# A change to a kernel

A Trainium2 kernel in raw Bass. Each change is traced through the code before it is run; then its result is given, and at the end why.

## The inputs

From the reference program:

~~~python
D_MODEL = 1024
BATCH = 1
SEQ = 512
DEPTH = 1
D_RNN = 1280
RNN_BLOCKS = 10
RNN_BW = D_RNN // RNN_BLOCKS
CONV_W = 4
LRU_C = 8.0
N_HEADS = 8
HEAD_DIM = 128
D_ATT = N_HEADS * HEAD_DIM
KV_RANK = 256
IDX_HEADS = 8
IDX_DIM = 64
TOPK_MAX = 256
Q_BLOCK = 128
IDX_SCALE = IDX_DIM ** -0.5 * IDX_HEADS ** -0.5
ATT_SCALE = HEAD_DIM ** -0.5
N_GROUPS = 4
EXP_PER_GROUP = 8
N_EXPERTS = N_GROUPS * EXP_PER_GROUP
TOP_K_INNER = 2
D_EXPERT = 512
MOE_BLOCK = 128
N_BRANCH = 2
EPS = 1e-6
SPLITS = (D_RNN, D_RNN, D_ATT, KV_RANK, IDX_HEADS * IDX_DIM, IDX_DIM, IDX_HEADS, N_BRANCH * D_MODEL)
D_IN = sum(SPLITS)
DEPTH_2 = 2
GRID_W = 64
NA_HEADS = 8
NA_HEAD_DIM = 64
NA_WIDTH = NA_HEADS * NA_HEAD_DIM
NA_WIN_ROWS = 8
NA_WIN_COLS = 16
NA_COL_BLOCK = NA_WIN_COLS
NA_KEY_COL_BLOCK = 2 * NA_WIN_COLS
DIFF_HEADS = 4
DIFF_HEAD_DIM = 64
DIFF_QK_WIDTH = DIFF_HEADS * 2 * DIFF_HEAD_DIM
DIFF_V_WIDTH = DIFF_HEADS * 2 * DIFF_HEAD_DIM
MLA_HEADS = 8
MLA_NOPE_DIM = 64
MLA_V_DIM = 64
def setup_inputs(seed=0):
    out = dict(first_inputs(seed))
    for name, value in second_inputs(seed + 1).items():
        if name != "x":
            out[name + "_2"] = value
    return out
def setup_inputs(seed=0):
    import zlib
    import numpy as np
    out = dict(_drawn_inputs(seed))
    spreads = {}
    factors = {'b_mod': 3.206,
     'norm1_g': 5.235,
     'conv_b': 6.79,
     'b_rg_a': 8.0,
     'b_rg_x': 8.0,
     'kv_norm_g': 8.0,
     'norm2_g': 7.306,
     'b_group': 7.373,
     'b_expert': 8.0,
     'final_g': 5.48,
     'b_gate_2': 8.0,
     'na_rpb_2': 8.0,
     'diff_lambda_2': 6.224,
     'diff_subln_g_2': 8.0,
     'mla_q_norm_g_2': 8.0,
     'mla_kv_norm_g_2': 8.0,
     'w_mla_qb_2': 5.013,
     'w_mla_kvb_2': 2.988}
    for name, (base, spread) in spreads.items():
        noise = np.random.default_rng([zlib.crc32(name.encode()), seed]).standard_normal(out[name].shape)
        drawn = base * np.exp(spread * noise) if base else spread * noise
        out[name] = __import__('jax').numpy.asarray(drawn.astype(out[name].dtype))
    for name, factor in factors.items():
        out[name] = (out[name] * factor).astype(out[name].dtype)
    return out
~~~

## The kernel

This version passes the check below. Parts that the changes do not touch are left out, as marked.

~~~python
from contextlib import ExitStack
import math
import numpy as np
import concourse.bass as bass
from concourse import mybir
P = 128
SEQ = 512
D = 1024
DC = D // P
NQB = SEQ // P
D_RNN = 1280
RC = D_RNN // P
CONV_W = 4
LRU_C = 8.0
HEADS = 8
KV_RANK = 256
KVC = KV_RANK // P
# ... lines 18 to 33 left out
D_FF = 2816
FFC = D_FF // P
# ... lines 36 to 40 left out
MQ_RANK = 384
MQC = MQ_RANK // P
MLA_QK = 96
NA_SCALE = 64 ** -0.5
DIFF_SCALE = 64 ** -0.5
MLA_SCALE = MLA_QK ** -0.5
NA_KEYS = [(0, 2), (0, 3), (1, 4), (2, 4)]
EARLY = 3
MIXED = ((("o", 0), ("g", 0)), (("o", 1), ("g", 1)), (("o", 2), ("o", 3)), (("o", 4), ("g", 2)), (("o", 5), ("o", 6)), (("o", 7),))
CHUNKS = 16
# ... lines 51 to 53 left out
MOD_SLOTS = 4 * D // P // 2
MG_SLOTS = 2 * D * D // (CHUNKS * P * P)
# ... lines 56 to 66 left out
def stream_plan():
    gates = [(f"{name}{m}", n * CHUNKS) for m in range(MG_SLOTS) for name, n in (("mg", 1), ("mod", MOD_SLOTS // MG_SLOTS))]
# ... lines 69 to 110 left out
class Bank:
    def __init__(self, ps, banks, full, free):
        self.ps, self.banks, self.full, self.free = ps, banks, full, free
        self.made, self.took = 0, 0
    def claim(self, pe):
        if self.made >= 2:
            pe.wait_ge(self.free, self.made - 1)
        b = self.banks[self.made % 2]
        self.made += 1
        return self.ps[:, b, :]
    def take(self, eng):
        b = self.banks[self.took % 2]
        self.took += 1
        eng.wait_ge(self.full, self.took)
        return self.ps[:, b, :]
def build(nc, xT, crow, wmod, wfirst, wlayers, consts, vectors, brow, lamv, rpb, w13, w2, out):
# ... lines 127 to 138 left out
    with ExitStack() as ctx:
# ... lines 140 to 157 left out
        ident, ones = K("ident"), K("ones")
# ... lines 159 to 171 left out
        negmax, rsum, rinv = sm(8), sm(8), sm(8)
# ... lines 173 to 195 left out
        PT = at("PT", 169, [P, NQB, SEQ])
        Bb = at("Bb", 177, [P, SEQ])
        Pb = at("Pb", 183, [P, 3, SEQ])
# ... lines 199 to 218 left out
        v2 = at("v2", 112, [P, NQB, SEQ])
        near = at("near", 120, [P, 2, 10 * P])
        rp = at("rp", 130, [P, 2, 3 * P])
        P2 = at("P2", 137, [P, 4, SEQ])
        PT2 = at("PT2", 145, [P, NQB, SEQ])
        PT2s = [PT2, at("PT2b", 181, [P, NQB, SEQ])]
        o2 = at("o2", 153, [P, 4, SEQ])
# ... lines 226 to 233 left out
        ml_gate = [sg[:, 0, :], sg[:, 1, :], sg3[:], P2[:, 3, :], sqb[:, 0, :], sqb[:, 1, :], acc[:], K("dist")[:, 0:SEQ]]
        cq = at("cq", 137, [P, MQC, SEQ])
        ckv2 = at("ckv2", 143, [P, KVC, SEQ])
# ... lines 237 to 240 left out
        vM = at("vM", 128, [P, NQB, SEQ])
# ... lines 242 to 248 left out
        g_hi = at("g_hi", 96, [P, FFC, SEQ], F32R)
        g_lo = at("g_lo", 140, [P, FFC, SEQ], F32R)
        g_f = at("g_f", 140, [P, FFC, SEQ])
# ... lines 252 to 261 left out
        A = Bank(ps, (0, 1), sem("a_full"), sem("a_free"))
        B = Bank(ps, (2, 3), sem("b_full"), sem("b_free"))
        dve_step, pool_step = sem("dve_step"), sem("pool_step")
# ... lines 265 to 275 left out
        sc_rdy, mx_rdy, exp_done, p_norm, turned, pt_rdy, att_rdy = (
            sem(n) for n in ("sc_rdy", "mx_rdy", "exp_done", "p_norm", "turned", "pt_rdy", "att_rdy"))
# ... lines 278 to 287 left out
        mixed_rows, h2_rdy, b1_rdy, summed, centered, x_rdy = (sem(n) for n in (
            "mixed_rows", "h2_rdy", "b1_rdy", "summed", "centered", "x_rdy"))
# ... lines 290 to 296 left out
        cnt = {"hi": 0, "t_a": 0, "t_d": 0, "sq_a": 0, "sq_d": 0, "sq_p": 0, "nv_a": 0, "nv_d": 0, "nv_p": 0, "dv": 0, "av": 0, "pv": 0}
        plan = {"at": -1, "owed": 0, "mod": 0}
        def after(eng, ins, s, key):
            ins.then_inc(s, 1)
            cnt[key] += 1
            eng.wait_ge(s, cnt[key])
        def chunk(pe, c, n=1):
            slot = c // CHUNKS
            if slot != plan["at"]:
                assert not plan["owed"]
# ... lines 307 to 313 left out
                if q is None:
# ... lines 315 to 318 left out
        def views(c, n=1):
            slot, o = c // CHUNKS, (c % CHUNKS) * P
            q = split_no(slot)
            if q is None:
# ... lines 323 to 328 left out
        def tile(pe, bank, c0, rhs, nk, m=P, wait=None):
            for k in range(nk):
                w = chunk(pe, c0 + k)
                if wait is not None:
                    wait(k)
                ins = pe.matmul(bank, w[:, 0:m], rhs[:, k, :], start=(k == 0), stop=(k == nk - 1))
                if k < nk - 1:
                    said(ins)
            return ins
        def tile3(pe, bank, c0, hi, lo, nk, m=P, wait=None):
            for k in range(nk):
                wh, wl = chunk(pe, c0 + k)
                if wait is not None:
                    wait(k)
                said(pe.matmul(bank, wh[:, 0:m], hi[:, k, :], start=(k == 0), stop=False))
                pe.matmul(bank, wh[:, 0:m], lo[:, k, :], start=False, stop=False)
                ins = pe.matmul(bank, wl[:, 0:m], hi[:, k, :], start=False, stop=(k == nk - 1))
            return ins
        def squares_pe(pe, n):
# ... lines 348 to 350 left out
            for s in range(NQB):
                ins = pe.matmul(b[:, s:s + 1], acc[:, s * P:(s + 1) * P], ones[:, 0:1], start=True, stop=True)
# ... lines 353 to 363 left out
        def squares(act, X, n, wait=None):
            for c in range(n):
                if wait is not None:
# ... lines 367 to 372 left out
        def weights_hi(act, c, ahead=2):
# ... lines 374 to 376 left out
            while cnt["hi"] < min(upto, len(split)) and split[cnt["hi"]] < min(slot + SLOTS - 1, end):
                q, g = cnt["hi"], split[cnt["hi"]]
# ... lines 379 to 381 left out
                act.activation(w_hi[:, q % HI_SLOTS, :], wring[:, g % SLOTS, :], ACT.Copy).then_inc(hi_rdy, 1)
                cnt["hi"] += 1
        def weights_lo(pool, slot):
            q = split_no(slot)
            if q is not None:
# ... lines 387 to 389 left out
        def norm_hi(act, b):
            for c in range(DC):
                cnt["t_a"] += 1
                act.wait_ge(t_rdy, cnt["t_a"])
                act.activation(x_hi[:, c, :], x_lo_f[b[1]][:, c, :], ACT.Identity, bias=b[0][:, c:c + 1]).then_inc(y_hi_rdy, 1)
# ... lines 395 to 409 left out
        def inverse_root(dve, width, eps):
            b = B.take(dve)
            dve.tensor_scalar(n_var, b[:, 0:NQB], 1.0 / width, eps, ALU.mult, ALU.add).then_inc(B.free, 1)
            dve.wait_ge(B.free, B.took)
            dve.reciprocal(n_rec, n_var).then_inc(norm_var, 1)
            cnt["nv_d"] += 1
            dve.wait_ge(norm_rstd, cnt["nv_d"])
            after(dve, dve.tensor_tensor(n_var, n_var, n_inv, ALU.mult), dve_step, "dstep")
            after(dve, dve.tensor_tensor(n_var, n_var, n_inv, ALU.mult), dve_step, "dstep")
            after(dve, dve.tensor_scalar(n_var, n_var, -0.5, 1.5, ALU.mult, ALU.add), dve_step, "dstep")
            dve.tensor_tensor(n_inv, n_inv, n_var, ALU.mult).then_inc(inv_rdy, 1)
        def spread(dve):
            dve.tensor_copy(rstd, B.take(dve)).then_inc(B.free, 1)
            dve.wait_ge(B.free, B.took)
# ... lines 424 to 429 left out
        def add_up(dve, X, c):
            dve.tensor_tensor(acc[:], X[:, 0, :] if c == 1 else acc[:], X[:, c, :], ALU.add).then_inc(summed, 1)
            cnt["sum"] = cnt.get("sum", 0) + 1
            dve.wait_ge(summed, cnt["sum"])
        def center(dve, X):
            b = B.take(dve)
            dve.tensor_scalar(acc[:], b, 1.0 / D, None, ALU.mult).then_inc(B.free, 1)
            dve.wait_ge(B.free, B.took)
# ... lines 438 to 441 left out
        def mean_pe(pe):
            cnt["sum_p"] = cnt.get("sum_p", 0) + DC - 1
            pe.wait_ge(summed, cnt["sum_p"])
            pe.matmul(B.claim(pe), ones, acc[:], start=True, stop=True).then_inc(B.full, 1)
        def normed(dve, X, Y, g, b, turn=False):
            sum_squares(dve, DC)
            inverse_var(dve, D, LN_EPS)
            for c in range(DC):
                after(dve, dve.scalar_tensor_tensor(out=X[:, c, :], in0=X[:, c, :], scalar=g[:, c:c + 1], in1=rstd,
                                                    op0=ALU.mult, op1=ALU.mult), dve_step, "dstep")
# ... lines 452 to 460 left out
        def scale_split(dve, X, to, g, b, rdy, turn=False):
# ... lines 462 to 466 left out
            for c in range(DC):
                y = x_lo_f[to][:, c, :]
                ins = dve.scalar_tensor_tensor(out=X[:, c, :] if turn else y, in0=X[:, c, :], scalar=g[:, c:c + 1], in1=rstd, op0=ALU.mult, op1=ALU.mult)
                if turn:
                    after(dve, ins, dve_step, "dstep")
# ... lines 472 to 486 left out
        A_ATT = A_ROWS = RC + 2 * RC + KVC + 4 + 1 + 1 + RC + 2 * DC + HEADS + HEADS + 2 * NQB + HEADS
        def woven(pe, c0, x, tiles, start, units):
            state = {}
            def fill(i):
                t, u = divmod(i - start, units)
# ... lines 492 to 495 left out
                n = DC // units
# ... lines 497 to 501 left out
                if u == units - 1:
                    ins.then_inc(A.full, 1)
            return fill
        def units_pe(pe, units, ready, Pb=Pb, fill=None):
            U = len(units)
            for i in range(U + 3):
                if i < U:
                    u = units[i]
                    k = cnt["pv"] + i
                    ready(i)
                    if k >= 2:
                        pe.wait_ge(exp_done, k - 1)
                    ins = pe.matmul(ps[:, 4 + k % 2, 0:u["nk"] * P], u["q"], u["k"], start=True, stop=True)
                    ins.then_inc(sc_rdy, 1)
                if fill is not None:
                    fill(i)
# ... lines 518 to 524 stand in the diff
                        ins = pe.transpose(ps[:, 6 + k % 2, j * P:(j + 1) * P], Pb[:, k % 3, j * P:(j + 1) * P], ident)
                    ins.then_inc(turned, 1)
                if i >= 3 and "sum" in units[i - 3]:
                    pe.wait_ge(pt_rdy, cnt["pv"] + i - 2)
                    units[i - 3]["sum"](pe)
            cnt["pv"] += U
        def units_dve(dve, units, Pb=Pb):
            U = len(units)
            def norm(i):
                k = cnt["dv2"] + i
                n = units[i]["nk"] * P
# ... lines 536 to 541 stand in the diff
                dve.wait_ge(sc_rdy, k + 1)
                s = ps[:, 4 + k % 2, 0:n]
                m = negmax[:, k % 4:k % 4 + 1]
                if "bias" in u:
                    b = u["bias"](dve)
                    if k >= 2:
                        dve.wait_ge(exp_done, k - 1)
                    after(dve, dve.scalar_tensor_tensor(out=Lb[:, k % 2, 0:n], in0=s, scalar=u["scale"], in1=b,
                                                        op0=ALU.mult, op1=ALU.add), dve_step, "dstep")
                    dve.reduce_max(m, Lb[:, k % 2, 0:n], AX_X, negate=True).then_inc(mx_rdy, 1)
# ... lines 552 to 568 stand in the diff
                    k = cnt["av2"] + i
                    n = u["nk"] * P
                    act.wait_ge(mx_rdy, k + 1)
# ... lines 572 to 579 stand in the diff
                    u = units[i - 2]
                    k = cnt["av2"] + i - 2
                    act.wait_ge(turned, k + 1)
                    t = ps[:, 6 + k % 2, 0:u["nk"] * P].rearrange("p (j q) -> p j q", q=P)
                    act.activation(PTs[u["h"] % len(PTs)][:, 0:u["nk"], u["qb"] * P:(u["qb"] + 1) * P], t, ACT.Copy).then_inc(pt_rdy, 1)
                if len(PTs) == 2:
                    finished(i)
                if between is not None:
                    between(i)
            cnt["av2"] += U
        cnt.update({"dv2": 0, "av2": 0, "dstep": 0, "astep": 0, "pfix": 0})
        def na_units():
            units, i0 = [], 0
# ... lines 593 to 610 stand in the diff
            cnt["near"] = cnt.get("near", 0) + 1
            dve.wait_ge(near_rdy, cnt["near"])
        def mla_units():
            units = []
# ... lines 615 to 627 stand in the diff
        pair_banks = ((4, 5), (2, 3))
        dsa = []
        for h in range(HEADS):
            for qb in range(NQB):
                dsa.append({"nk": qb + 1, "qb": qb, "h": h, "scale": DSA_SCALE,
                            "q": qT[:, h, qb * P:(qb + 1) * P], "k": kT[:, h, 0:(qb + 1) * P]})
                def bias(dve, h=h, qb=qb):
# ... lines 635 to 637 left out
                    after(dve, dve.scalar_tensor_tensor(
                        out=Bb[:, 0:n], in0=d, scalar=-(2.0 ** (-8.0 * (h + 1) / HEADS)),
                        in1=sel[:, o:o + qb + 1, :].rearrange("p j q -> p (j q)"), op0=ALU.mult, op1=ALU.add),
                        dve_step, "dstep")
                    return Bb[:, 0:n]
                dsa[-1]["bias"] = bias
            def total(pe, h=h):
                b = A.claim(pe)
                for j in range(NQB):
                    ins = pe.matmul(b[:, j * P:SEQ], vS[:, j, h * P:(h + 1) * P], PT[:, j, j * P:SEQ],
# ... lines 648 to 652 left out
        def layer_pe(pe, l):
# ... lines 654 to 658 left out
            def values(c0, wait=None):
                for j in range(NQB):
                    b = A.claim(pe)
                    for k in range(DC):
# ... lines 663 to 669 left out
                        if j == 0 and wait is not None:
                            wait(k)
                        xh, xl = (x[:, k, j * P:(j + 1) * P] for x in xa)
                        said(pe.matmul(b, xh, wh, start=(k == 0), stop=False))
                        pe.matmul(b, xh, wl, start=False, stop=False)
                        ins = pe.matmul(b, xl, wh, start=False, stop=(k == DC - 1))
                    ins.then_inc(A.full, 1)
# ... lines 677 to 682 stand in the diff
            values(base["df_v"])
            def turn(perm, m, n=P):
                pe.wait_ge(A.free, m)
                pe.matmul(B.claim(pe)[0:n, :], perm[0:n, 0:n], raw[0:n, (cnt["rp"]) % 2, :], start=True, stop=True).then_inc(B.full, 1)
                cnt["rp"] += 1
            for m in range(8):
                tile3(pe, A.claim(pe), base["df_qk"] + m * DC, *xa, DC).then_inc(A.full, 1)
                if m >= 1:
                    turn(K("perm_d"), A.made - 1)
            turn(K("perm_d"), A.made)
            pe.wait_ge(B.free, B.made)
            pe.wait_ge(roped, l * 16 + 8)
            U = len(pairs)
            fill = woven(pe, base["df_g"], xa, DC, 1, 2)
            for i in range(U + 3):
                if i < U:
                    h, qb = pairs[i]
                    k = l * U + i
# ... lines 701 to 707 left out
                if 2 <= i < U + 2:
                    k = l * U + i - 2
# ... lines 710 to 712 left out
                    for j in range(NQB):
                        ins = pe.transpose(ps[:, 6 + k % 2, j * P:(j + 1) * P], P2[:, 2 * (k % 2), j * P:(j + 1) * P], ident)
                    ins.then_inc(pair_turned, 1)
                if i >= 3 and pairs[i - 3][1] == NQB - 1:
                    h = pairs[i - 3][0]
                    pe.wait_ge(pair_pt, l * U + i - 2)
                    b = A.claim(pe)
                    for j in range(NQB):
                        ins = pe.matmul(b, v2[:, j, h * P:(h + 1) * P], PT2s[h % 2][:, j, :], start=(j == 0), stop=(j == NQB - 1))
                    ins.then_inc(A.full, 1)
            for m in range(MQC + KVC):
# ... lines 724 to 729 left out
            kr_copied = A.made
            for n, step in enumerate(MIXED):
# ... lines 732 to 736 left out
                if n in (1, 3):
                    squares_pe(pe, (MQC, KVC)[n // 2])
# ... lines 739 to 742 left out
            pe.wait_ge(lat_rdy, (l + 1) * (MQC + KVC))
            for h in range(HEADS):
                tile(pe, A.claim(pe)[0:MLA_QK, :], base["qb"] + h * MQC, cq, MQC, MLA_QK).then_inc(A.full, 1)
                if h >= 1:
                    turn(K("perm_m"), A.made - 1, MLA_QK)
            turn(K("perm_m"), A.made, MLA_QK)
            for h in range(0, HEADS, 2):
                tile(pe, A.claim(pe), base["kvb_k"] + (h // 2) * KVC, ckv2, KVC).then_inc(A.full, 1)
            for s_ in range(NQB):
                b = A.claim(pe)
                for k in range(KVC):
                    ins = pe.matmul(b, ckv2[:, k, s_ * P:(s_ + 1) * P], chunk(pe, base["kvb_v"] + 4 * k, 4), start=(k == 0), stop=(k == KVC - 1))
                    if k < KVC - 1:
                        said(ins)
# ... lines 757 to 762 stand in the diff
                out_tile(base["ml_o"] + 4 * m, 2, m)
            pe.wait_ge(merged_rdy, (l + 1) * 3 * DC)
            for m in range(DC):
# ... lines 766 to 768 left out
            for m in range(FFC):
# ... lines 770 to 772 left out
            for m in range(DC):
                tile3(pe, B.claim(pe), base["ffn_out"] + m * FFC, g_hi, g_lo, FFC,
                     wait=(lambda k: pe.wait_ge(hid_rdy, l * FFC + k + 1)) if m == 0 else None).then_inc(B.full, 1)
            mean_pe(pe)
            norm_pe(pe, DC)
        def layer_act(act, l):
            def copy(to, n=P):
                act.activation(to, A.take(act)[0:n, :], ACT.Copy).then_inc(A.free, 1)
            base = {name: end1 + l * size2 + c for name, c in two.items()}
            def gate(to, branch, m):
                act.activation(to, A.take(act), ACT.Tanh, scale=0.5, bias=half_b[l][:, branch * DC + m:branch * DC + m + 1]).then_inc(A.free, 1)
            def na_gates(i):
                if i >= 6 and i % 4 == 2:
                    gate(uT[:, (i - 6) // 4, :], 0, (i - 6) // 4)
            def na_weights(i):
# ... lines 788 to 792 left out
            def ml_gates(i):
                if 10 <= i <= 26 and i % 4 == 2:
                    gate(ml_gate[i // 4 + 1], 2, i // 4 + 1)
            def ml_weights(i):
                if i in (9, 17, 25):
                    weights_hi(act, base["ml_g"] + (i // 8 - 1) * CHUNKS)
            for j in range(NA_TILES):
                weights_hi(act, end1 + l * size2 + two["na_v"] + (CHUNKS if j == NA_TILES - 1 else 0))
                copy(v2[:, j, :])
# ... lines 802 to 811 stand in the diff
                weights_hi(act, end1 + l * size2 + two["df_v"] + (CHUNKS if s_ == NQB - 1 else 0))
                copy(v2[:, s_, :])
            for m in range(8):
# ... lines 815 to 818 left out
            U = len(pairs)
            for i in range(U + 3):
                if i < U:
                    k = l * U + i
                    if k >= 2:
                        act.wait_ge(pair_turned, k - 1)
                    for a in range(2):
                        act.wait_ge(pair_mx, 2 * k + a + 1)
                        act.activation(P2[:, 2 * (k % 2) + a, :], ps[:, pair_banks[k % 2][a], :], ACT.Exp,
                                       bias=negmax[:, 2 * (k % 2) + a:2 * (k % 2) + a + 1], scale=DIFF_SCALE,
                                       accum_out=rsum[:, 2 * (k % 2) + a:2 * (k % 2) + a + 1]).then_inc(pair_exp, 1)
                if 2 <= i < U + 2:
                    k = l * U + i - 2
                    act.wait_ge(pair_turned, k + 1)
                    h, qb = pairs[i - 2]
                    act.activation(PT2s[h % 2][:, :, qb * P:(qb + 1) * P], ps[:, 6 + k % 2, :].rearrange("p (j q) -> p j q", q=P),
                                   ACT.Copy).then_inc(pair_pt, 1)
                df_gates(i)
                if i >= 3 and pairs[i - 3][1] == NQB - 1:
                    copy(o2[:, pairs[i - 3][0], :])
                if i % 4 == 2:
                    weights_hi(act, base["df_g"] + (i // 4) * CHUNKS)
            act.wait_ge(A.free, A.took)
            squares(act, o2[:, 0:1, :], 1)
            for h in range(4):
                if h + 1 < 4:
                    squares(act, o2[:, h + 1:h + 2, :], 1)
                weights_hi(act, end1 + l * size2 + two["cq"] + h * DC)
                copy(cq[:, h, :] if h < MQC else ckv2[:, h - MQC, :])
                root(act)
            for m in range(4 - MQC, KVC):
# ... lines 850 to 852 left out
            latents_copied = A.took
# ... lines 854 to 857 left out
            squares(act, cq, MQC)
# ... lines 859 to 861 left out
            squares(act, ckv2, KVC)
# ... lines 863 to 871 left out
            act.wait_ge(merged_rdy, (3 * l + 2) * DC)
            for h in range(0, HEADS, 2):
                b = A.take(act)
                act.activation(k96[0:64, h, :], b[0:64, :], ACT.Copy)
# ... lines 876 to 885 stand in the diff
                weights_hi(act, end1 + l * size2 + two["out2"] + m * DC)
            squares(act, hT, DC, lambda c: act.wait_ge(centered, DC + 2 * DC * l + c + 1))
            root(act)
            norm_hi(act, (V(f"ln1_b{l}"), 1))
            for m in range(FFC):
                weights_hi(act, end1 + l * size2 + two["ffn_in"] + 2 * m * DC)
                act.activation(g_f[:, m, :], A.take(act), ACT.Silu).then_inc(A.free, 1)
            for c in range(0, DC * FFC, CHUNKS):
# ... lines 894 to 898 left out
        def layer_dve(dve, l):
            step = lambda ins: after(dve, ins, dve_step, "dstep")
            TT, TS, STT = dve.tensor_tensor, dve.tensor_scalar, dve.scalar_tensor_tensor
            def merge(n, m):
                k = (3 * l + n) * DC + m
                g = (uT[:, m, :], df_gate[:, m, :], ml_gate[m])[n]
                STT(out=g, in0=g, scalar=1.0, in1=B.take(dve), op0=ALU.add, op1=ALU.mult).then_inc(B.free, 1)
                dve.wait_ge(B.free, B.took)
# ... lines 907 to 915 left out
            def heads_split():
                for c in range(4):
                    step(dve.tensor_copy(o_hi[:, c, :], o2[:, c, :]))
                    TT(o_lo[:, c, :], o2[:, c, :], o_hi[:, c, :].bitcast(F32), ALU.subtract).then_inc(o2_rdy, 1)
            def rope(x, to, cos, sin, n=P):
                step(TT(to, x, cos, ALU.mult))
                TT(x, B.take(dve)[0:n, :] if n != 32 else B.take(dve)[64:MLA_QK, :], sin, ALU.mult).then_inc(B.free, 1)
                dve.wait_ge(B.free, B.took)
# ... lines 924 to 931 stand in the diff
            a += 4
            for m in range(8):
                dve.wait_ge(A.free, a + m + 1)
                rope(raw[:, m % 2, :], qk2[:, m, :], K("cos_d"), K("sin_d")).then_inc(roped, 1)
            a += 8
            U = len(pairs)
            def pair(i):
                k = l * U + i
                c = 2 * (k % 2)
                dve.wait_ge(pair_exp, 2 * (k + 1))
                step(dve.reciprocal(rinv[:, c:c + 2], rsum[:, c:c + 2]))
                step(TT(rinv[:, c + 1:c + 2], rinv[:, c + 1:c + 2], lam_neg[:, l:l + 1], ALU.mult))
                step(TS(P2[:, c + 1, :], P2[:, c + 1, :], rinv[:, c + 1:c + 2], None, ALU.mult))
                STT(out=P2[:, c, :], in0=P2[:, c, :], scalar=rinv[:, c:c + 1], in1=P2[:, c + 1, :], op0=ALU.mult, op1=ALU.add).then_inc(pair_norm, 1)
            for i in range(U):
                k = l * U + i
                for q in range(2):
                    c = 2 * (k % 2) + q
                    dve.wait_ge(pair_sc, 2 * k + q + 1)
                    step(dve.reduce_max(negmax[:, c:c + 1], ps[:, pair_banks[k % 2][q], :], AX_X, negate=True))
                    TS(negmax[:, c:c + 1], negmax[:, c:c + 1], DIFF_SCALE, None, ALU.mult).then_inc(pair_mx, 1)
                if i >= 1:
                    pair(i - 1)
            pair(U - 1)
            a += 4 + DC
            for h in range(4):
# ... lines 958 to 961 left out
                STT(out=o2[:, h, :], in0=o2[:, h, :], scalar=subg[:, l:l + 1], in1=rstd, op0=ALU.mult, op1=ALU.mult).then_inc(o_rdy, 1)
            dve.wait_ge(A.free, a)
            a += MQC + KVC + 1 + EARLY
            dve.wait_ge(o_rdy, 4 * (l + 1))
            heads_split()
            for n, parts in enumerate(MIXED):
# ... lines 968 to 970 left out
                if n in (1, 3):
                    sum_squares(dve, (MQC, KVC)[n // 2])
                    inverse_root(dve, (MQ_RANK, KV_RANK)[n // 2], EPS)
                elif n in (2, 4):
                    X, c_n, g = ((cq, MQC, V(f"mq_g{l}")), (ckv2, KVC, V(f"mkv_g{l}")))[n // 4]
# ... lines 976 to 980 left out
            TT(t, B.take(dve)[64:MLA_QK, :], K("sin_m")[64:MLA_QK, :], ALU.mult).then_inc(B.free, 1)
            step(TT(x, x, K("cos_m")[64:MLA_QK, :], ALU.mult))
            dve.wait_ge(B.free, B.took)
            TT(x, x, t, ALU.add).then_inc(kr_rdy, 1)
            dve.wait_ge(kr_rdy, l + 1)
            dve.tensor_copy(k96[64:MLA_QK, :, :], krT[64:MLA_QK, :].unsqueeze(1).broadcast_to((32, HEADS, SEQ))).then_inc(keys_rdy, 1)
            for h in range(HEADS):
                dve.wait_ge(A.free, a + h + 1)
# ... lines 989 to 996 stand in the diff
            def residual(where):
                for m in range(DC):
                    STT(out=hT[:, m, :], in0=x_hi[:, m, :].bitcast(F32), scalar=DN_ALPHA, in1=B.take(dve), op0=ALU.mult, op1=ALU.add).then_inc(B.free, 1)
                    dve.wait_ge(B.free, B.took)
# ... lines 1001 to 1006 left out
            for m in range(FFC):
                dve.wait_ge(A.free, a + m + 1)
                TT(g_f[:, m, :], B.take(dve), g_f[:, m, :], ALU.mult).then_inc(B.free, 1)
                dve.wait_ge(B.free, B.took)
                step(dve.tensor_copy(g_hi[:, m, :], g_f[:, m, :]))
                TT(g_lo[:, m, :], g_f[:, m, :], g_hi[:, m, :].bitcast(F32), ALU.subtract).then_inc(hid_rdy, 1)
            a += FFC
            assert a == A2 + (l + 1) * A_LAYER, (a, A2, A_LAYER)
            residual(1)
            center(dve, hT)
            if l < LAYERS - 1:
                normed_split(dve, hT, 0, V(f"ln2_g{l}"), V(f"ln2_b{l}"))
# ... lines 1019 to 1025 stand in the diff
        def _(sp):
            for q in range(4):
                if q == 1:
                    sp.dma_start(vec[:], vectors).then_inc(vec_in, 16)
# ... lines 1030 to 1042 left out
            def part13(p, a, src):
                for j in range(4):
                    if not (isinstance(p, int) and p == 0):
                        sp.wait_ge(used13[a], 4 * p + j - 3)
                    sp.dma_start(mring[:, 6 * a + j, :], src(j)).then_inc(part_in[6 * a + j], 16)
            def part2(p, a, src):
                for j in range(2):
# ... lines 1050 to 1053 left out
                    sp.dma_start(mring[:, 6 * a + 4 + j, :], src(j)).then_inc(part_in[6 * a + 4 + j], 16)
            assert router == 4
# ... lines 1056 to 1086 left out
        def _(pool):
# ... lines 1088 to 1094 left out
            def better_root(n):
                step = lambda ins: after(pool, ins, pool_fix, "pfix")
# ... lines 1097 to 1102 left out
            between = one["ckv"] // CHUNKS + 2
            for slot in range(n_slots1):
                for n in {between: (0, 1), between + 1: (2, 3), between + 2: (4, 5, 6), between + 3: (7, 8), between + 4: (9,)}.get(slot, ()):
# ... lines 1106 to 1142 left out
            for l in range(LAYERS):
# ... lines 1144 to 1148 left out
                def near_bias(h):
# ... lines 1150 to 1157 left out
                    for n, (lo, hi) in enumerate(NA_KEYS):
                        w = hi - lo
                        ins = pool.tensor_tensor(
                            near[:, h % 2, i0 * P:(i0 + w) * P].rearrange("p (t r c) -> p t r c", r=GRID_ROWS, c=16),
                            rp[:, h % 2, (lo - n + 1) * P:(hi - n + 1) * P].rearrange("p (t r c) -> p t r c", r=GRID_ROWS, c=16),
# ... lines 1163 to 1176 left out
        def _(act):
# ... lines 1178 to 1186 left out
            for n in range(RC):
                weights_hi(act, one["xr"] + n * DC)
                act.activation(xr[:, n, CONV_W - 1:CONV_W - 1 + SEQ], A.take(act), ACT.Copy).then_inc(A.free, 1)
            def decay(n):
                act.wait_ge(gate_s, n + 1)
                act.activation(xr[:, n, 0:SEQ], lru_a[:, n, :], ACT.Tanh, scale=0.5).then_inc(gate_t, 1)
            for n in range(RC):
# ... lines 1194 to 1196 left out
                act.activation(lru_t[:, n % 2, 0, :], A.take(act), ACT.Sigmoid, bias=V("b_rg_a")[:, n:n + 1]).then_inc(A.free, 1)
                act.activation(lru_t[:, n % 2, 1, :], A.take(act), ACT.Tanh, scale=0.5, bias=hbx[:, n:n + 1]).then_inc(A.free, 1)
# ... lines 1199 to 1202 left out
            for n in range(RC):
                act.activation(lru_a[:, n, :], lru_a[:, n, :], ACT.Exp, scale=-1.0).then_inc(decay_rdy, 1)
# ... lines 1205 to 1211 left out
            def gelu(n):
# ... lines 1213 to 1215 left out
                act.activation(lru_t[:, n % 2, 2, :], A.take(act), ACT.Gelu_apprx_tanh).then_inc(A.free, 1)
            parts = [(ckv[:, c, :], SEQ, 1.0) for c in range(KVC)] + [(qi[:, m, :], SEQ, 1.0) for m in range(4)]
            parts += [(ki[:], SEQ, 1.0), (wi_s, NQB * IDX_HEADS, IDX_SCALE)]
            for n, (to, width, scale) in enumerate(parts):
                square_root(n)
                weights_hi(act, one["ckv"] + n * DC)
                act.activation(to, A.take(act)[:, 0:width], ACT.Copy, scale=scale).then_inc(A.free, 1)
            act.wait_ge(A.free, A.took)
# ... lines 1224 to 1227 left out
            squares(act, ckv, KVC)
            root(act)
            act.wait_ge(gh_rdy, RC)
            for m in range(2 * DC):
                weights_hi(act, one[f"mg{m // 2}"] + (m % 2) * DC)
                to = mixT if m < DC else gb
                act.activation(to[:, m % DC, :], A.take(act), ACT.Sigmoid).then_inc(A.free, 1)
            act.wait_ge(ckv_rdy, KVC)
# ... lines 1236 to 1244 left out
            for h in range(HEADS):
                weights_hi(act, one["q"] + h * DC)
                act.activation(qT[:, h, :], A.take(act), ACT.Copy).then_inc(A.free, 1)
            weights_hi(act, one["uk"])
            for h in range(HEADS):
                act.activation(kT[:, h, :], A.take(act), ACT.Copy).then_inc(A.free, 1)
            for s in range(NQB):
                for n in range(2):
                    act.activation(vS[:, s, n * SEQ:(n + 1) * SEQ], A.take(act), ACT.Copy).then_inc(A.free, 1)
            def att_out(u):
                b = A.take(act)
                act.activation(a_hi[:, u["h"], :], b, ACT.Copy)
                act.activation(qT[:, u["h"], :], b, ACT.Copy).then_inc(A.free, 1)
            units_act(act, dsa, att_out)
# ... lines 1259 to 1262 left out
            for r in range(NQB):
                for n in range(2):
                    act.activation(u_tok[:, r, n * SEQ:(n + 1) * SEQ], A.take(act), ACT.Copy).then_inc(A.free, 1)
# ... lines 1266 to 1268 left out
            act.activation(T("ge"), T("gd"), ACT.Exp).then_inc(gl_exp, 1)
            act.wait_ge(e_diff, 1)
            act.activation(T("ex"), T("d"), ACT.Exp).then_inc(e_exp, 1)
# ... lines 1272 to 1276 left out
            def y_out(p, a):
# ... lines 1278 to 1280 left out
                act.activation(ysb[:, a, :], ps[:, 5 + a, :], ACT.Copy).then_inc(y_done[a], 1)
# ... lines 1282 to 1313 left out
            act.activation(lam_two[:, 0:4], lam_prod[:, 0:4], ACT.Exp).then_inc(lam_exp, 1)
# ... lines 1315 to 1318 left out
        def _(dve):
            dve.wait_ge(vec_in, 16)
            step = lambda ins: after(dve, ins, dve_step, "dstep")
            dve.wait_ge(c_silu, 1)
            def mod_tile(w, m):
                return dve.scalar_tensor_tensor(out=w, in0=w, scalar=1.0, in1=csil, op0=ALU.mult, op1=ALU.mult, accum_out=mod[:, m:m + 1])
# ... lines 1325 to 1360 left out
            after(dve, dve.tensor_scalar(hsp, hsp, LRU_C, None, ALU.mult), dve_step, "dstep")
# ... lines 1362 to 1365 left out
                after(dve, dve.tensor_scalar(rnn[:, n, :], xr[:, n, 0:SEQ], cw[:, n:n + 1], cb[:, n:n + 1], ALU.mult, ALU.add), dve_step, "dstep")
# ... lines 1367 to 1376 left out
                after(dve, dve.tensor_scalar(t[:, 1, :], t[:, 1, :], 0.5, 0.5, ALU.mult, ALU.add), dve_step, "dstep")
# ... lines 1378 to 1439 left out
            after(dve, dve.tensor_scalar(sel[:, 0, :], c0, MASKED / OUT_OF_SIGHT, None, ALU.mult), dve_step, "dstep")
# ... lines 1441 to 1458 left out
            for m in range(DC):
                dve.wait_ge(A.free, a_free_gr + RC + m + 1)
                dve.tensor_tensor(mixT[:, m, :], B.take(dve), mixT[:, m, :], ALU.mult).then_inc(B.free, 1)
# ... lines 1462 to 1465 left out
            for m in range(DC):
                dve.tensor_tensor(gb[:, m, :], B.take(dve), gb[:, m, :], ALU.mult).then_inc(B.free, 1)
                dve.wait_ge(B.free, B.took)
                after(dve, dve.tensor_tensor(mixT[:, m, :], mixT[:, m, :], gb[:, m, :], ALU.add), dve_step, "dstep")
                after(dve, dve.tensor_copy(mix_hi[:, m, :], mixT[:, m, :]), dve_step, "dstep")
# ... lines 1471 to 1486 left out
            dve.tensor_copy(T("lg"), B.take(dve)[:, 0:NQB * (GROUPS + EXPERTS)]).then_inc(B.free, 1)
            dve.wait_ge(B.free, B.took)
# ... lines 1489 to 1541 left out
            dve.wait_ge(B.free, B.took)
# ... lines 1543 to 1641 left out
        def _(pe):
# ... lines 1643 to 1688 left out
            pe.wait_ge(ckv_rdy, KVC)
            for m in range(HEADS):
                tile(pe, A.claim(pe), one["uk"] + m * KVC, ckv, KVC).then_inc(A.full, 1)
# ... lines 1692 to 1700 left out
            units_pe(pe, dsa, lambda i: (pe.wait_ge(ix_rel, NQB * IDX_HEADS), pe.wait_ge(A.free, A.made)) if i == 0 else None)
# ... lines 1702 to 1736 left out
            pe.wait_ge(A.free, A.made)
            pe.wait_ge(B.free, B.made)
# ... lines 1739 to 1808 left out
def _chunks(w, nk=None):
# ... lines 1810 to 1857 left out
    for n_, (lo, hi) in enumerate(NA_KEYS):
# ... lines 1859 to 1908 left out
        qb = i["w_mla_qb_2"][l].reshape(MQ_RANK, HEADS, MLA_QK)
# ... lines 1910 to 1961 left out
~~~

## The check

Each version is built for the chip and then run in the instruction-level simulator with its race detector on. The run must end, and the outputs must be finite and agree with the reference within bounds. A version can fail by a data race, a semaphore race, a deadlock, NaN or inf, wrong values, a read of memory that it has not written, or a refusal by the build. The simulator fills memory that was never written with NaN and refuses most reads of bytes that still belong to an earlier tile.

## Change 1, to the kernel above

~~~diff
--- before.py
+++ after.py
@@ -518,7 +518,10 @@
                 if 2 <= i < U + 2:
                     u = units[i - 2]
                     k = cnt["pv"] + i - 2
-                    pe.wait_ge(p_norm, k + 1)
+                    if "summed" in u:
+                        pe.wait_ge(exp_done, k + 1)
+                    else:
+                        pe.wait_ge(p_norm, k + 1)
                     if k >= 2:
                         pe.wait_ge(pt_rdy, k - 1)
                     for j in range(u["nk"]):
@@ -536,6 +539,12 @@
                 dve.wait_ge(exp_done, k + 1)
                 after(dve, dve.reciprocal(rinv[:, k % 4:k % 4 + 1], rsum[:, k % 4:k % 4 + 1]), dve_step, "dstep")
                 dve.tensor_scalar(Pb[:, k % 3, 0:n], Pb[:, k % 3, 0:n], rinv[:, k % 4:k % 4 + 1], None, ALU.mult).then_inc(p_norm, 1)
+            def divide(h):
+                r = 64 * (h % 2)
+                b = B.take(dve)
+                after(dve, dve.reciprocal(o2[r:r + 64, h // 2, :], b[64 - r:P - r, :]), dve_step, "dstep")
+                dve.tensor_tensor(o2[r:r + 64, h // 2, :], b[r:r + 64, :], o2[r:r + 64, h // 2, :], ALU.mult).then_inc(B.free, 1)
+                dve.wait_ge(B.free, B.took)
             for i, u in enumerate(units):
                 k = cnt["dv2"] + i
                 n = u["nk"] * P
@@ -552,17 +561,25 @@
                 else:
                     after(dve, dve.reduce_max(m, s, AX_X, negate=True), dve_step, "dstep")
                     dve.tensor_scalar(m, m, u["scale"], None, ALU.mult).then_inc(mx_rdy, 1)
-                if i >= 1:
+                if i >= 1 and "summed" not in u:
                     norm(i - 1)
-            norm(U - 1)
+                if i >= 6 and i % 4 == 2 and "summed" in u:
+                    divide(u["h"] - 1)
+            if "summed" in u:
+                divide(u["h"])
+            else:
+                norm(U - 1)
             cnt["dv2"] += U
-        def units_act(act, units, sums, Pb=Pb, PTs=(PT,), gates=None, between=None):
+        def units_act(act, units, sums, Pb=Pb, PTs=(PT,), gates=None, between=None, pv_before=None):
             U = len(units)
             def finished(i):
                 if gates is not None:
                     gates(i)
                 if i >= 3 and "sum" in units[i - 3]:
-                    sums(units[i - 3])
+                    if sums is not None:
+                        sums(units[i - 3])
+                    else:
+                        act.wait_ge(B.full, pv_before + units[i - 3]["h"] + 1)
             for i in range(U + 3):
                 if i < U:
                     u = units[i]
@@ -572,8 +589,11 @@
                     if k >= 3:
                         act.wait_ge(turned, k - 2)
                     src, sc = (Lb[:, k % 2, 0:n], 1.0) if "bias" in u else (ps[:, 4 + k % 2, 0:n], u["scale"])
-                    act.activation(Pb[:, k % 3, 0:n], src, ACT.Exp, bias=negmax[:, k % 4:k % 4 + 1], scale=sc,
-                                   accum_out=rsum[:, k % 4:k % 4 + 1]).then_inc(exp_done, 1)
+                    if "summed" in u:
+                        act.activation(Pb[:, k % 3, 0:n], src, ACT.Exp, bias=negmax[:, k % 4:k % 4 + 1], scale=sc).then_inc(exp_done, 1)
+                    else:
+                        act.activation(Pb[:, k % 3, 0:n], src, ACT.Exp, bias=negmax[:, k % 4:k % 4 + 1], scale=sc,
+                                       accum_out=rsum[:, k % 4:k % 4 + 1]).then_inc(exp_done, 1)
                 if len(PTs) == 1:
                     finished(i)
                 if 2 <= i < U + 2:
@@ -593,18 +613,19 @@
             for h in range(HEADS):
                 r, i0 = 64 * (h % 2), 0
                 for n, (lo, hi) in enumerate(NA_KEYS):
-                    units.append({"nk": hi - lo, "qb": n, "h": h, "scale": NA_SCALE,
+                    units.append({"nk": hi - lo, "qb": n, "h": h, "scale": NA_SCALE, "summed": True,
                                   "q": qk2[r:r + 64, h // 2, n * P:(n + 1) * P], "k": qk2[r:r + 64, 4 + h // 2, lo * P:hi * P],
                                   "bias": lambda dve, h=h, a=i0, b=i0 + hi - lo, n=n: (
                                       wait_near(dve, h) if n == 0 else None, near[:, h % 2, a * P:b * P])[1]})
                     i0 += hi - lo
                 def total(pe, h=h, r=r):
-                    b = A.claim(pe)
+                    b = B.claim(pe)
                     for n, (lo, hi) in enumerate(NA_KEYS):
                         for j in range(lo, hi):
-                            ins = pe.matmul(b[r:r + 64, n * P:(n + 1) * P], v2[:, j, h * 64:(h + 1) * 64],
-                                            PT2s[h % 2][:, j - lo, n * P:(n + 1) * P], start=(j == lo), stop=(j == hi - 1))
-                    ins.then_inc(A.full, 1)
+                            x = PT2s[h % 2][:, j - lo, n * P:(n + 1) * P]
+                            pe.matmul(b[r:r + 64, n * P:(n + 1) * P], v2[:, j, h * 64:(h + 1) * 64], x, start=(j == lo), stop=(j == hi - 1))
+                            ins = pe.matmul(b[64 - r:P - r, n * P:(n + 1) * P], ones[:, 0:64], x, start=(j == lo), stop=(j == hi - 1))
+                    ins.then_inc(B.full, 1)
                 units[-1]["sum"] = total
             return units
         def wait_near(dve, h):
@@ -615,13 +636,14 @@
             for h in range(HEADS):
                 r = 64 * (h % 2)
                 for qb in range(NQB):
-                    units.append({"nk": NQB, "qb": qb, "h": h, "scale": MLA_SCALE,
+                    units.append({"nk": NQB, "qb": qb, "h": h, "scale": MLA_SCALE, "summed": True,
                                   "q": q96[0:MLA_QK, h, qb * P:(qb + 1) * P], "k": k96[0:MLA_QK, h, :]})
                 def total(pe, h=h, r=r):
-                    b = A.claim(pe)
+                    b = B.claim(pe)
                     for j in range(NQB):
-                        ins = pe.matmul(b[r:r + 64, :], vM[:, j, h * 64:(h + 1) * 64], PT2[:, j, :], start=(j == 0), stop=(j == NQB - 1))
-                    ins.then_inc(A.full, 1)
+                        pe.matmul(b[r:r + 64, :], vM[:, j, h * 64:(h + 1) * 64], PT2[:, j, :], start=(j == 0), stop=(j == NQB - 1))
+                        ins = pe.matmul(b[64 - r:P - r, :], ones[:, 0:64], PT2[:, j, :], start=(j == 0), stop=(j == NQB - 1))
+                    ins.then_inc(B.full, 1)
                 units[-1]["sum"] = total
             return units
         pairs = [(h, qb) for h in range(4) for qb in range(NQB)]
@@ -677,6 +699,7 @@
             values(base["na_v"], lambda k: pe.wait_ge(x_rdy, 2 * DC * l + k + 1))
             for m in range(8):
                 tile3(pe, A.claim(pe), base["na_qk"] + m * DC, *xa, DC).then_inc(A.full, 1)
+            assert B.made == B2 + l * B_LAYER, (B.made, B2)
             units_pe(pe, na_units(), lambda i: pe.wait_ge(A.free, A.made) if i == 0 else None, P2, woven(pe, base["na_g"], xa, DC, 3, 4))
             for m in range(DC):
                 out_tile(base["na_o"] + 4 * m, 0, m)
@@ -757,6 +780,7 @@
                 ins.then_inc(A.full, 1)
             pe.wait_ge(roped, l * 16 + 16)
             pe.wait_ge(keys_rdy, l + 1)
+            assert B.made == B2 + l * B_LAYER + B_MLA, (B.made - B2, B_MLA)
             units_pe(pe, mla_units(), lambda i: pe.wait_ge(A.free, A.made) if i == 0 else None, P2,
                      woven(pe, base["ml_g"], xa, DC - EARLY, 7, 4))
             for m in range(DC):
@@ -802,10 +826,7 @@
             for m in range(8):
                 weights_hi(act, end1 + l * size2 + two["na_qk"] + m * DC)
                 copy(qk2[:, m, :])
-            def na_out(u):
-                r = 64 * (u["h"] % 2)
-                act.activation(o2[r:r + 64, u["h"] // 2, :], A.take(act)[r:r + 64, :], ACT.Copy).then_inc(A.free, 1)
-            units_act(act, na_units(), na_out, P2, PT2s, na_gates, na_weights)
+            units_act(act, na_units(), None, P2, PT2s, na_gates, na_weights, B2 + l * B_LAYER)
             for m in (0, 4):
                 weights_hi(act, base["na_o"] + 4 * m)
             for s_ in range(NQB):
@@ -876,10 +897,7 @@
                 act.activation(k96[0:64, h + 1, :], b[64:P, :], ACT.Copy).then_inc(A.free, 1)
             for s_ in range(NQB):
                 copy(vM[:, s_, :])
-            def mla_out(u):
-                r = 64 * (u["h"] % 2)
-                act.activation(o2[r:r + 64, u["h"] // 2, :], A.take(act)[r:r + 64, :], ACT.Copy).then_inc(A.free, 1)
-            units_act(act, mla_units(), mla_out, P2, (PT2,), ml_gates, ml_weights)
+            units_act(act, mla_units(), None, P2, (PT2,), ml_gates, ml_weights, B2 + l * B_LAYER + B_MLA)
             for m in (0, 4):
                 weights_hi(act, base["ml_o"] + 4 * m)
             for m in range(DC):
@@ -924,8 +942,7 @@
                 return TT(to, to, x, ALU.add)
             a = A2 + l * A_LAYER
             units_dve(dve, na_units(), P2)
-            a += 4 + 8 + HEADS + DC
-            dve.wait_ge(A.free, a)
+            a += 4 + 8 + DC
             heads_split()
             for m in range(DC):
                 merge(0, m)
@@ -989,8 +1006,7 @@
                 rope(raw[0:MLA_QK, h % 2, :], q96[0:MLA_QK, h, :], K("cos_m")[0:MLA_QK, :], K("sin_m")[0:MLA_QK, :], MLA_QK).then_inc(roped, 1)
             a += HEADS + HEADS // 2 + NQB
             units_dve(dve, mla_units(), P2)
-            a += HEADS + DC - EARLY
-            dve.wait_ge(A.free, a)
+            a += DC - EARLY
             heads_split()
             for m in range(DC):
                 merge(2, m)
@@ -1019,7 +1035,10 @@
             else:
                 normed(dve, hT, hT, V(f"ln2_g{l}"), V(f"ln2_b{l}"))
         A2 = RC + 2 * RC + KVC + 4 + 1 + 1 + RC + 2 * DC + HEADS + HEADS + 2 * NQB + HEADS + 2 * NQB
-        A_LAYER = 4 + 8 + HEADS + DC + 4 + 8 + 4 + DC + MQC + KVC + 1 + HEADS + HEADS // 2 + NQB + HEADS + DC + FFC
+        A_LAYER = 4 + 8 + DC + 4 + 8 + 4 + DC + MQC + KVC + 1 + HEADS + HEADS // 2 + NQB + DC + FFC
+        B2 = 2 + DC + 2 + DC + DC + 2 + 1 + 1 + DC + 2 + 1 + 2
+        B_MLA = HEADS + DC + 8 + 2 * 4 + DC + 2 * 2 + 1 + HEADS
+        B_LAYER = B_MLA + HEADS + DC + DC + 3 + FFC + DC + 3
         cnt["rp"] = 0
         block = ctx.enter_context(nc.Block())
         @block.sync
~~~

### Trace

1. Hunks in order.
 - units_pe: for "summed" units the transpose waits exp_done instead of p_norm.
 - units_dve: new `divide(h)` on B banks and o2; `norm` skipped for summed units.
 - units_act: a `pv_before` argument; with sums None it waits B.full; exp of "summed" units loses accum_out.
 - na_units, mla_units: "summed" flag; totals move from A to B, with an extra `ones[:, 0:64]` matmul into the other 64 partitions.
 - layer_pe: two asserts on B.made.
 - layer_act: na_out and mla_out removed.
 - layer_dve: two `dve.wait_ge(A.free, a)` removed, and HEADS dropped from a.
 - Constants: A_LAYER loses 2*HEADS; B2, B_MLA, B_LAYER are new.

2. Does p_norm stay consistent? Only dsa units increment it, and dsa runs first. Later units are all summed and wait `exp_done >= k+1`, with k continuing from cnt["pv"]. Each unit gives exp_done one increment in either branch, so first k=32 waits 33. Pb[k%3] is rewritten by ACT after `turned >= k-2`, which means unit k-3 was transposed. Closed.

3. The removed norm also made DVE wait exp_done before reusing small buffers. Is negmax[k%4] now overwritten early? DVE at unit k waits sc_rdy k+1; PE issued that score after exp_done k-1, so exp k-2 is finished, and k-4 with it. Lb has its own explicit wait on exp_done k-1. Score banks 4 and 5 are reused only after the same exp_done. rsum and rinv are not touched by summed units. For the later df pairs, divide(7) follows a sum that waited for every pt_rdy, hence every exp.

4. The totals in PSUM. For r=0 the values go to partitions 0-63 and sums to 64-127; for r=64 the reverse. Two groups are open together in one bank, but in different quadrants. The Trainium skill's PSUM page says first_mm clears only the bank × the quadrants written, so neither clears the other. Groups for n=0..3 follow each other in disjoint columns, filling 512. `ones` was already a matmul operand with acc, so the consts are loaded. x is [keys, queries], so ones.T @ x puts the denominator in all 64 rows.

5. divide operands: the reciprocal reads one PSUM input at partition 64-r and writes o2 at r, 64 partitions starting at 0 or 64. The multiply has one PSUM input b[r:r+64] and one SBUF input o2[r:r+64], written just before and waited for through `after`. This stays within one PSUM tensor input. The result is numerator over denominator. B.free is incremented by the last reader, and DVE waits for it.

6. Count of divides: i=6 gives h=1 so divide(0); i=10 divide(1); i=30 divide(6); after the loop divide(7). That is eight takes against eight claims. Does i=6 block? DVE issues mx_rdy for unit 6 before divide(0). PE at trip 6 needs exp_done 5 for score 6 and for transposing unit 4, then pt_rdy 4 for sum 0, which ACT gave at its trip 5. No cycle. Sum 2 claims the bank of sum 0, which divide(0) freed.

7. PT2 reuse in MLA, a single buffer. ACT runs finished(i) before the copy when len(PTs) is 1. At i=6 it waits `B.full >= pv_before + 1`, then copies unit 4 into PT2. PE at i=6 transposes unit 4 first, then sums head 0, so ACT cannot copy before the sum. The NA case has two buffers and its first reuse at i=10. The last wait, pv_before+8, also precedes ACT overwriting v2 for df_v.

8. B counts. From NA to MLA: 8 sums, 8 na_o, 8 turns, 2 for each of 4 df heads, 8 df_o, 2*2 latent norms, 1 kr turn, 8 q turns: 53, which is B_MLA. The rest: 8 sums, 8 ml_o, 8 out2, 3, 22 ffn_in, 8 ffn_out, 3. This matches mean_pe plus norm_pe and the ffn loop. B2 is 8+8+8+8 plus 13, which is 45; part of the first stage that it counts is left out, but a mismatch would be caught by the new assert. B2 is assigned before the block bodies call the layers.

9. A counts: the sums no longer claim A, so 4+8+DC before df_v and DC-EARLY in MLA. A_LAYER drops 16, matching the assert at the layer's end. The rope waits `A.free >= a+m+1` shift accordingly.

10. The removed A.free waits had two jobs: o2 and the gates. o2 is now written and read on DVE, with `dve.wait_ge(B.free, B.took)` after each divide, so heads_split is safe. The gates: merge(2, m) reads ml_gate[m]. The woven ACT gates run at i=10..26, before ACT's last pt copies, so divide(7) follows them. Closed for MLA.

11. NA gates run at i=6,10,...,34. Gate 6 at i=30 is before the pt copy at i=31. Gate 7 at i=34 follows the last pt copy at i=33, so divide(7) does not order it. What orders the write of uT[:, 7, :] before merge(0, 7)? ACT next waits B.full and then runs `for m in (0, 4): weights_hi(act, base["na_o"] + 4 * m)`. These activations follow gate 7 on ACT, which is strict FIFO by the Trainium skill's TensorE page. na_o is 32 chunks, two slots. If ahead=2 means the slot and the next, the call before them covers the first na_o slot and the call after gate 7 converts the second, holding tiles 4-7. PE then needs hi_rdy for tile 7, and merge(0, 7) takes B.full after it. The lines setting `upto` and na_weights are left out, so this chain is likely, not proven.

12. Other neighbours: near's refill by Pool waits on a line left out. k96, vM and qk2 keep their old order. Banks 2 and 3 carry only the sums while units run; df pairs use them after `pe.wait_ge(B.free, B.made)`.

13. Weighing: no certain fault appears. The riskiest access is merge(0, 7) reading uT[:, 7, :], closed by the hi_rdy chain through `weights_hi(act, base["na_o"] + 4 * m)`. If that chain does not hold, a data race is the likely first failure. The forecast is a pass with that reservation.

Verdict before the run: it passes the check (chance of passing: 66 in 100).

### Result

The version failed with a data race.

~~~text
RaceCondition: Single-core race (core 0)
READ(uT_50) without proper synchronization with prior op WRITE(uT_50) which is Activation instruction #570, but this READ is only synchronized with Activation instructions through #569.
Prior Instruction I-3123 : ACT Activation wait:S[a_full]>=124 out=[dt.float32@uT_50_set+3584:[[4096, 128], [1, 512]]] in=[dt.float32@ps_set+512:[[4096, 128], [1, 512]], dt.float32@small_56_set+269:[[448, 128], [1, 1]], 0.5, 0] func=ActivationFunctionType.Tanh  update:S[a_free]++1
Current Instruction I-6957 : DVE TensorScalarPtr wait:S[b_full]>=61 out=[dt.float32@uT_50_set+3584:[[4096, 128], [1, 512]]] in=[dt.float32@uT_50_set+3584:[[4096, 128], [1, 512]], 1, dt.float32@ps_set+1024:[[4096, 128], [1, 512]]] op0=AluOpType.add reverse0=False op1=AluOpType.mult reverse1=False apply_transpose=False is_tensor_scalar_addr=False is_scalar_tensor_tensor=True is_tensor_tensor_scan=False negate_second_output=False  update:S[b_free]++1
~~~

## Trying a fix

Step 11 names this access; its hoped-for chain fails. Activation #570 is gate 7 writing `uT[:, 7, :]`; `merge(0, 7)`, waiting `b_full` 61, is ordered only through #569. The deleted NA `dve.wait_ge(A.free, a)` must return with the new `a`, 104 + 20 = 124.

~~~diff
--- before.py
+++ after.py
@@ -944,4 +944,5 @@
             units_dve(dve, na_units(), P2)
             a += 4 + 8 + DC
+            dve.wait_ge(A.free, a)
             heads_split()
             for m in range(DC):
~~~

Gate 7's own increment brings `A.free` to 124, so the wait orders every NA gate before the merges. PE issues that gate's tile at trip 34, before the last sum, and needs no merge for it, so no cycle appears. In MLA the last gate at trip 26 precedes pt copies that `divide(7)` follows, so no wait is needed there. The remaining risk is a second fault in the MLA part, which the failed run had not reached. Chance of passing: 88 in 100.

The patched version passed the check.

The run confirms that the restored NA wait cures the race and that MLA passes this check without its old wait; the patched version was not run on a chip. Standing before `heads_split()`, which does not read `uT`, the wait also holds that split back until gate 7 is done. One deleted line returns, and the divides stay on DVE.

## Why change 1 failed

The rule is that a semaphore wait orders its reader after every producer its count covers. Before the change, the NA wait on A.free covered both the head copies and the gates; moving the heads to DVE made only the first part needless.

A chip could be harmed: the Trainium skill's architecture page says engines run in parallel and order only through semaphores, so DVE may read a stale gate. No chip run shows it.

The trace in hindsight. Step 11 reached the exact pair and then wrongly judged it ordered, as "likely, not proven". It supposed that `weights_hi(act, base["na_o"] + 4 * m)` after the gate converts weights that PE must await for tile 7.

That assumed the calls still issue something that tile 7 needs. The printed loop `while cnt["hi"] < min(upto, len(split))` issues only slots not yet converted, and `na_weights` runs on earlier trips, so the later calls likely added nothing that tile 7 needs. The body of `na_weights` and the line that sets `upto` are left out, so that reason is inferred; the message settles only that the read is ordered through #569, so no conversion issued after gate 7 orders it. What the diff did print was a removed A.free wait whose `a` counted DC gates, with no wait on A.free put in its place.

Step 13 called this access closed, with a reservation that named a data race if the chain failed. Step 10 holds for MLA: its gates end before the last copies, and the patched version passed with no wait restored there. The counts of 53 and 45 in step 8 recount correctly.

To carry over. When a change removes a semaphore wait, list every producer that its count covered. For each one whose data is still used after it, find an increment ordered at or after that producer that the reader waits for, directly or through waits on another engine, as `divide(7)` does in MLA.
